# One trunk layer: gated MLP, windowed attention, gated merge and feed-forward

A Trainium2 kernel in Tile, and a series of changes to it. Each change is traced through the code, then its result is given.

The weights stream through the kernel as numbered pieces: `load_to` keeps up to five `wraw` tiles in flight, and `split_to` cuts each piece into a high part on ScalarE and a low part on VectorE for the TensorE products. `begin(i)` loads and splits ahead for piece `i` and runs the tasks that `at` has booked under that number, which places evacuations, transposes and pool changes between the products. Wide groups keep four `C` banks and, from their first shared quad on, four `P` banks, and in a shared quad products of summed activation and weight blocks replace some of the plain products. All PSUM tiles share the tag `bank` with eight slots, and SBUF pools open and close on a left and a right stack as the phases pass. Tile derives the semaphores from the tile accesses, and the code's order under `tc.manual_schedule()` fixes the rest.

## The inputs

The reference program's inputs, by name, type and shape:

~~~text
x: float32 [1, 256, 2048]
norm_mix: float32 [1, 2048]
w_in: float32 [1, 2048, 9216]
gm_ln_g: float32 [1, 1024]
gm_ln_b: float32 [1, 1024]
gm_w_s: float32 [1, 8, 128, 128]
gm_b_s: float32 [1, 8, 128]
na_rpb: float32 [1, 16, 15, 31]
w_branch: float32 [1, 2048, 2048]
w_out: float32 [1, 2048, 2048]
norm_ffn: float32 [1, 2048]
w_up: float32 [1, 2048, 11008]
conv_k: float32 [1, 3, 11008]
conv_b: float32 [1, 11008]
w_down: float32 [1, 5504, 2048]
norm_final: float32 [2048]
~~~

## The kernel

This version passes the check below. Parts that the changes do not touch are left out, as marked.

~~~python
from contextlib import ExitStack
import concourse.bass as bass
import concourse.tile as tile
from concourse import mybir
from concourse._compat import with_exitstack
from concourse.masks import make_identity
F32 = mybir.dt.float32
F32R = mybir.dt.float32r
AF = mybir.ActivationFunctionType
OP = mybir.AluOpType
AX = mybir.AxisListType
PSUM = bass.MemoryType.PSUM
T = 256
D = 2048
NT = T // 128
KD = D // 128
GMW = 1024
GMG = 8
HEADS = 16
NAW = 1024
DFF = 5504
NF = DFF // 128
IN_COLS = 2 * GMW + 3 * NAW + 2 * D
U0, V0, Q0, K0, VA0, GA0, GB0 = 0, 1024, 2048, 3072, 4096, 5120, 7168
RPB_R, RPB_C = 15, 31
NEG = -1e30
ROWS = T // 64
NBLK = 4
WIN = 32
WIN0 = (0, 8, 24, 32)
UNION = 40
HPG = 4
RUN = (ROWS - 1) * RPB_C + WIN
RMS_EPS = 1e-6
LN_EPS = 1e-5
LOAD_AHEAD = 5
SPLIT_AHEAD = 3
WAKE = 17
V_QUADS, V_ORDER = ((5, 6), (0, 1, 6, 7, 8, 9, 10, 11, 12, 13, 2, 3, 4, 5, 14, 15))
VA_QUADS, VA_ORDER = ((2, 4, 6), (6, 7, 0, 1, 2, 3, 10, 11, 4, 5, 14, 15, 12, 13, 8, 9))
X_TURN = ((0, 0), (3, 1), (1, 2), (4, 2), (5, 3), (2, 4), (6, 6), (7, 9))
SPLIT_TO = (3, 4, 4, 7, 8, 8, 11, 12, 12)
STATS_AT, NORM_AT, LN_AT, LATE_AT, ATTN_AT = ((7, 8, 10, 11, 13, 14, 15, 16), 17, 31, 33, 2)
LOAD_ROWS, LOAD_WS, LOAD_LN, LOAD_LATE = ((8, 11, 14, 17), 30, (24, 26, 28), 20)
GELU_AT = (21, 18)
X_SUMS = ((1, 3, 4), (2, 6, 9), (6, 18, 19))
GATE_PAIRS = (2, 4, 6)
GATE_QUADS = ((2, 4, 6), (1, 3, 5))
GATE_ORDER = (tuple(range(16)), (0, 1, 4, 5, 2, 3, 8, 9, 6, 7, 12, 13, 10, 11, 14, 15))
OUT_PAIRS = (3, 5)
OUT_QUADS = ((3, 5), (1, 3))
OUT_ORDER = (tuple(range(16)), (0, 1, 6, 7, 2, 3, 10, 11, 4, 5, 8, 9, 12, 13, 14, 15))
TURN_X2 = (13, 1)
Y_GAP = 224
DOWN_PAIRS = (3, 5, 7, 9, 10, 12, 14, 16, 17, 19)
DOWN_QUADS = (DOWN_PAIRS, (2, 4, 6, 8, 9, 11, 13, 14, 16, 18))
@with_exitstack
def trunk_kernel(ctx, tc, x, x_t, vecs, w_in, ln_g, ln_b, w_st, b_s, rpb, w_branch, w_out, w_up, w_down,
                 norm_final, out):
    nc = tc.nc
    ctx.enter_context(tc.manual_schedule())
    def pool(name, side="left", bufs=1, space=None):
        kw = {} if space is None else {"space": space}
        st = ExitStack()
        p = st.enter_context(tc.tile_pool(name=name, bufs=bufs, side=side, reuse_waits="tile", **kw))
        return p, st
    def keep(name, side="left", bufs=1, space=None):
        p, st = pool(name, side, bufs, space)
        ctx.push(st)
        return p
    psum = keep("psum", bufs=8, space=PSUM)
    const = keep("const")
    wpool = keep("weights")
    tmp = keep("tmp")
    hpool = keep("hT")
    ypool, y_st = pool("yT", "right")
    junk = tmp.tile([128, 512], F32, name="junk")
    def bank():
        return psum.tile([128, 512], F32, name="bank")
    pieces = []
    def plan(src, row0, nk, blocks):
        first = len(pieces)
        for k in range(0, nk, 2):
            pieces.append((src, row0 + k * 128, min(2, nk - k), blocks, 128 * src.shape[-1]))
        return first
    def plan_wide(src, row0, order, c0):
        first = len(pieces)
        for k in order:
            pieces.append((src, row0 + k * 128, 2, (c0, 512, 1, 0), 512))
        return first
    raw, split_t = {}, {}
    whole, units = {}, {}
    n_loaded = [0]
    n_split = [0]
    def load_to(n):
        while n_loaded[0] < min(n, len(pieces)):
# ... lines 97 to 102 left out
            w = wpool.tile([128, 2, 512], F32, name="wraw", bufs=LOAD_AHEAD)
# ... lines 104 to 107 left out
            elif nb == 1:
                nc.sync.dma_start(
                    w[:, :kn, :cn],
                    bass.AP(tensor=src.tensor, offset=src.offset + r0 * ld + c0,
                            ap=[[ld, 128], [step, kn], [1, cn]]))
            else:
                for b in range(nb):
                    nc.sync.dma_start(
# ... lines 116 to 121 left out
    def split_to(n):
        while n_split[0] < min(n, len(pieces)):
# ... lines 124 to 127 left out
            h = wpool.tile([128, 2, 512], F32R, name="whi", bufs=SPLIT_AHEAD + 1)
            l = wpool.tile([128, 2, 512], F32R, name="wlo", bufs=SPLIT_AHEAD + 1)
            m = cn * nb
            def part(k):
                nc.scalar.activation(h[:, k, :m], w[:, k, :m], AF.Copy)
                nc.vector.tensor_sub(l[:, k, :m], w[:, k, :m], h[:, k, :m].bitcast(F32))
# ... lines 134 to 147 left out
    def at(i, f):
        tasks.setdefault(i, []).append(f)
    cur = [0]
    def run_tasks(i):
        while tasks.get(i):
            tasks[i].pop(0)()
    def begin(i):
        cur[0] = i
        load_to(i + LOAD_AHEAD)
        if i < len(SPLIT_TO):
            run_tasks(i)
            split_to(SPLIT_TO[i])
        else:
            split_to(i + SPLIT_AHEAD + 1)
            run_tasks(i)
    def natural(src, row0, nk, c0, cn, acts, done):
        n0 = plan(src, row0, nk, (c0, cn, 1, 0))
        return ("nat", n0, nk, cn, acts, done)
    def stationary(src, row0, nk, c0, cn, nb, cs, acts, done):
        n0 = plan(src, row0, nk, (c0, cn, nb, cs))
        return ("ws", n0, nk, cn * nb, acts, done)
# ... lines 169 to 171 left out
        def high(k):
            for b, p in enumerate(ps):
                nc.tensor.matmul(p, h[:, k - k0, b * 128:(b + 1) * 128], acts(k), start=k == 0, stop=k == nk - 1)
        def low(k):
            for b, p in enumerate(ps):
                nc.tensor.matmul(p[:, :T], l[:, k - k0, b * 128:(b + 1) * 128], acts(k)[:, 0, :],
                                 start=False, stop=False)
# ... lines 179 to 202 left out
    def run_group(g, by_block=0):
        kind, n0, nk, m, acts, done = g
        nblk = NT if kind == "nat" else m // 128
        n1 = n0 + (nk + 1) // 2
        ps = None
        for i in range(n0, n1 - by_block):
            begin(i)
            h, l = split_t.pop(i)
            if ps is None:
                ps = [bank() for _ in range(nblk)]
            if kind == "ws":
                spread_products(g, ps, i, h, l)
                continue
            for b in range(nblk):
                products(g, ps, i, b, h, l)
        if not by_block:
            done(ps, n1)
            return
        for b in range(nblk):
            for i in range(n1 - by_block, n1):
                if b == 0:
                    begin(i)
                products(g, ps, i, b, *split_t[i])
            done(ps, b)
    def wide(src, row0, order, c0, acts, quads, room, done, sums=None, odd=None, stored=None, split_room=None):
        n0 = plan_wide(src, row0, order, c0)
        boxes = {}
        for n, q in enumerate(quads):
            i = n0 + 2 * q
            own = odd if odd and n % 2 else split_room or room
            whole[i] = whole[i + 1] = None
            units[i], units[i + 1] = 1, 2
            b = boxes[q] = {}
            if stored:
                b["acts"] = {}
                at(i - 4, lambda b=b, k=order[2 * q]: stored(k // 2, b["acts"]))
            else:
                b["acts"] = sums[order[2 * q]]
            at(i - 3, lambda i=i, b=b: weight_sums(i, b, room))
            at(i - 2, lambda b=b, own=own: weight_sums_split(b, own))
        return ("wide", n0, order, acts, quads, boxes, done)
    def sum_acts_at(i, j, box, pair, room, name, early=False):
        at(i, lambda: act_sums(pair(), box, room, early))
        at(j, lambda: act_sums_split(box, room, name))
    def triple(p, x, h, l, st, sp):
        xh, xl = x
        nc.tensor.matmul(p, xh, h, start=st, stop=False)
        nc.tensor.matmul(p, xl, h, start=False, stop=False)
        nc.tensor.matmul(p, xh, l, start=False, stop=sp)
    def act_blocks(w, a11, a21, a12, a22):
        s3, n1, p2, s4 = (w[:, n * 128:(n + 1) * 128] for n in range(4))
        nc.vector.tensor_sub(s3, a11, a21)
        nc.vector.tensor_sub(n1, a22, a21)
        nc.vector.tensor_add(p2, n1, a11)
        nc.vector.tensor_sub(s4, a12, p2)
    def act_sums(a, box, room, early):
        w = room("f", F32)
        f = w[:, 0].rearrange("p (k t) -> p k t", k=2)
        if early:
            for kk in range(2):
                nc.scalar.activation(f[:, kk], xr[:, 2 * a + kk], AF.Copy, scale=gmix[:, 2 * a + kk:2 * a + kk + 1])
        else:
            nc.vector.tensor_add(f, a[:, :, 0, :].bitcast(F32), a[:, :, 1, :].bitcast(F32))
        act_blocks(w[:, 1], *(f[:, k, t * 128:(t + 1) * 128] for k in range(2) for t in range(2)))
        box["w"] = w
    def act_sums_split(box, room, name):
        w = box.pop("w")
        o = room(name, F32R)
        nc.scalar.activation(o[:, 0], w[:, 1], AF.Copy)
        nc.vector.tensor_sub(o[:, 1], w[:, 1], o[:, 0].bitcast(F32))
        box["s"] = sums_of(o)
    def sums_of(o):
        return [(o[:, 0, n * 128:(n + 1) * 128], o[:, 1, n * 128:(n + 1) * 128]) for n in range(4)]
    def weight_sums(i, box, room):
        r0, r1 = whole.pop(i), whole.pop(i + 1)
        t13, t24 = room("t13", F32), room("t24", F32)
        nc.vector.tensor_add(t13[:, 0], r0[:, 0], r0[:, 1])
        nc.vector.tensor_add(t24[:, 1], t13[:, 0], r1[:, 1])
        nc.vector.tensor_add(t13[:, 1], r0[:, 1], r1[:, 1])
        nc.vector.tensor_add(t24[:, 0], r1[:, 0], t24[:, 1])
        box["w"] = (t13, t24)
    def weight_sums_split(box, room):
        u = []
        for name, t in zip(("13", "24"), box.pop("w")):
            h, l = room("h" + name, F32R), room("l" + name, F32R)
            nc.scalar.activation(h, t, AF.Copy)
            nc.vector.tensor_sub(l, t, h.bitcast(F32))
            u.append((h, l))
        box["t"] = {1: [x[:, 0] for x in u[0]], 3: [x[:, 1] for x in u[0]],
                    2: [x[:, 1] for x in u[1]], 4: [x[:, 0] for x in u[1]]}
    def run_wide(g, tail=0):
        kind, n0, order, acts, quads, boxes, done = g
        n1 = n0 + len(order)
        P = C = None
        def x_of(k, t):
            a = acts(k)
            return a[:, 0, t * 128:(t + 1) * 128], a[:, 1, t * 128:(t + 1) * 128]
        def plain(i, t, c):
            h, l = split_t[i]
            triple(C[t][c], x_of(order[i - n0], t), h[:, c], l[:, c], i == n0, i == n1 - 1)
        for i in range(n0, n1 - tail):
            begin(i)
            q, r = divmod(i - n0, 2)
            if C is None:
                c = [bank() for _ in range(4)]
                C = [c[:2], c[2:]]
            if q not in quads:
                for t, c in ((0, 0), (0, 1), (1, 0), (1, 1)) if i > 1 else ((0, 0), (1, 0), (0, 1), (1, 1)):
                    plain(i, t, c)
                split_t.pop(i)
                continue
            st, sp = q == quads[0], q == quads[-1]
            k, k1 = order[2 * q:2 * q + 2]
            if r == 0:
                if st:
                    P = [bank() for _ in range(4)]
                (h0, l0), (h1, l1) = split_t[i], split_t[i + 1]
                triple(P[0], x_of(k, 0), h0[:, 0], l0[:, 0], st, sp)
                triple(C[0][0], x_of(k1, 0), h1[:, 0], l1[:, 0], False, False)
                triple(C[0][1], boxes[q]["acts"]["s"][3], h1[:, 1], l1[:, 1], False, False)
                split_t.pop(i)
                split_t.pop(i + 1)
                continue
            S, W = boxes[q]["acts"]["s"], boxes[q]["t"]
            triple(P[1], S[1], *W[1], st, sp)
            triple(P[3], S[0], *W[3], st, sp)
            triple(P[2], S[2], *W[2], st, sp)
            triple(C[1][0], x_of(k1, 1), *W[4], False, False)
            if sp:
                done[0](P, i)
        if not tail:
            done[1](C, n1)
            return
        for t in range(NT):
            for c in range(2):
                for i in range(n1 - tail, n1):
                    if t == 0 and c == 0:
                        begin(i)
                    plain(i, t, c)
                done[1](C, t, c)
    def finish_tasks():
        i = cur[0] + 1
        while any(tasks.values()):
            run_tasks(i)
            i += 1
    ident = const.tile([128, 128], F32)
    make_identity(nc, ident)
    xin, xin_st = pool("xin")
    xs = xin.tile([128, NT, D], F32)
    xr = xin.tile([128, KD, T], F32, name="xr")
    def load_x(c0, n):
        nc.sync.dma_start(xs[:, :, c0:c0 + n],
                          bass.AP(tensor=x.tensor, offset=x.offset + c0, ap=[[D, 128], [128 * D, NT], [1, n]]))
    def load_xt(k, n, queue=None):
        (queue or nc.sync).dma_start(xr[:, k:k + n], x_t[:, k:k + n])
    gmix = const.tile([128, KD], F32)
    gffn = const.tile([128, KD], F32)
    ck = const.tile([128, 4, 2 * NF], F32)
    nc.scalar.dma_start(gmix, vecs[:, 0:KD])
    load_xt(1, 1, nc.scalar)
    def load_late():
        nc.sync.dma_start(gffn, vecs[:, KD:2 * KD])
        nc.sync.dma_start(ck.rearrange("p a b -> p (a b)"), vecs[:, 2 * KD:])
    def load_ws():
        nc.sync.dma_start(gm_pool["wsT"], w_st)
    one = const.tile([128, 1], F32)
    nc.vector.memset(one, 1.0)
    def sqrt_ready():
        nc.scalar.activation(one, one, AF.Sqrt)
    sqrt_ready()
    wake = bank()
    def keep_awake(n):
        for _ in range(n):
            nc.tensor.transpose(wake[:, :128], ident, ident)
    keep_awake(WAKE)
    def rstd(name, ssum, n, eps):
        w = ssum.shape[-1]
        a = const.tile([128, w], F32, name=name + "_a")
        r = const.tile([128, w], F32, name=name + "_r")
        s = const.tile([128, w], F32, name=name + "_s")
        nc.vector.tensor_scalar(a, ssum, 1.0 / n, float(eps), op0=OP.mult, op1=OP.add)
        nc.scalar.activation(s, a, AF.Sqrt)
        nc.vector.reciprocal(r, s)
        nc.vector.tensor_mul(s, r, r)
        nc.vector.tensor_mul(s, s, a)
        nc.vector.tensor_scalar(s, s, -0.5, 1.5, op0=OP.mult, op1=OP.add)
        nc.vector.tensor_mul(r, r, s)
        return r
    def bcast_cols(r):
        rb = const.tile([128, T], F32, name="rb")
        p = bank()
        for t in range(NT):
            nc.tensor.matmul(p[:, t * 128:(t + 1) * 128], r[:, t:t + 1].to_broadcast([128, 128]), ident,
                             start=True, stop=True)
        nc.scalar.activation(rb, p[:, :T], AF.Copy)
        return rb
# ... lines 399 to 408 left out
    def split_plain(p, dst):
        nc.scalar.activation(dst[:, 0, :], p, AF.Copy)
        nc.vector.tensor_sub(dst[:, 1, :], p, dst[:, 0, :].bitcast(F32))
    def new_pair(p, name):
        t = p.tile([128, 2, 2, T], F32R, name=name)
        pair_of[p, name] = t
        return [t[:, kk] for kk in range(2)]
# ... lines 416 to 419 left out
    def x_split(k):
        a, g = xT[k], gmix[:, k:k + 1]
        nc.scalar.activation(a[:, 0, :], xr[:, k], AF.Copy, scale=g)
        nc.vector.scalar_tensor_tensor(a[:, 1, :], xr[:, k], g, a[:, 0, :].bitcast(F32), op0=OP.mult, op1=OP.subtract)
    def x_chunk(c):
        for k in (2 * c, 2 * c + 1):
            x_split(k)
    yT = []
    first_rooms = ("t13", "t24", "h13", "h24", "l13", "l24", "s0", "s1", "s2")
    def first_room(name, dt):
        return ypool.tile([128, 2, 512], dt, name=f"y{first_rooms.index('t13' if name == 'f' else name)}")
    def open_y():
        for k in range(KD // 2):
            yT.extend(new_pair(ypool, f"y{k}"))
        ypool.tile([128, Y_GAP // 4], F32, name="gap")
# ... lines 435 to 445 left out
    def add_sums(ps, x):
        for t in range(NT):
            for c in range(2):
                (nc.vector.tensor_sub if c else nc.vector.tensor_add)(x[t][c], ps[t][c], x[t][c])
    def ev_v_sums(P, i):
        def go():
            v = gm_pool["v"] = [gm_pool["p"].tile([128, GMW], F32, name=f"vg{t}") for t in range(NT)]
            gm_pool["v4"] = [[v[t][:, c * 512:(c + 1) * 512] for c in range(2)] for t in range(NT)]
            post_sums(P, gm_pool["v4"], junk)
        at(i + 1, go)
    def ev_v(ps, i):
        add_sums(ps, gm_pool["v4"])
        su = gm_pool["sum"] = const.tile([128, NT], F32, name="vsum")
        def gelu(t):
            v = gm_pool["v"][t]
            nc.scalar.activation(v, v, AF.Gelu_apprx_tanh, scale=st1["r"][:, t:t + 1], accum_out=su[:, t:t + 1])
# ... lines 462 to 464 left out
    def ln_stats():
        i = cur[0]
        nm = const.tile([128, NT], F32, name="nmu")
        s2 = const.tile([128, NT], F32, name="vs2")
        s4 = const.tile([128, NT, 2], F32, name="vs4")
        nr = const.tile([128, NT], F32, name="nmr")
# ... lines 471 to 473 left out
        def squares(t):
            for c in range(2):
                nc.scalar.activation(junk, gm_pool["v"][t][:, c * 512:(c + 1) * 512], AF.Square,
                                     bias=nm[:, t:t + 1], accum_out=s4[:, t, c:c + 1])
        def scale():
            nc.vector.tensor_add(s2, s4[:, :, 0], s4[:, :, 1])
            box["r"] = rstd("ln", s2, GMW, LN_EPS)
            nc.vector.tensor_mul(nr, nm, box["r"])
        def normal(t):
            v = gm_pool["v"][t]
            nc.scalar.activation(v, v, AF.Identity, scale=box["r"][:, t:t + 1], bias=nr[:, t:t + 1])
        def affine(t):
            v = gm_pool["v"][t]
            nc.vector.tensor_mul(v, v, gm_pool["g"])
            nc.vector.tensor_add(v, v, gm_pool["b"])
# ... lines 489 to 494 left out
    def ev_u(j):
        def done(ps, i):
            G = gm_pool["p"]
            if j == 0:
                gm_pool["u"] = [G.tile([128, T], F32, name=f"u{b}") for b in range(8)]
# ... lines 500 to 502 left out
            def act():
                for b in range(4):
                    nc.scalar.activation(gm_pool["u"][j * 4 + b], us[b], AF.Gelu_apprx_tanh)
# ... lines 506 to 509 left out
    def combine(ps):
        outs = []
        bs = []
        for p in ps:
            t = tmp.tile([128, T], F32, name="tb", bufs=3)
            nc.scalar.activation(t, p[:, T:], AF.Copy)
            a = tmp.tile([128, T], F32, name="ta", bufs=6)
# ... lines 517 to 519 left out
    def mix(g):
# ... lines 521 to 524 left out
        y = gm_pool["p"].tile([128, T], F32, name="ya", bufs=1)
# ... lines 526 to 530 left out
    def ev_va_sums(P, i):
        def go():
            va = at_pool["va"] = [first_room(n, F32) for n in ("t13", "t24")]
            at_pool["va4"] = [[v[:, c] for c in range(2)] for v in va]
            post_sums(P, at_pool["va4"], junk)
        at(i + 1, go)
# ... lines 537 to 539 left out
        def scale():
            for t in range(NT):
                nc.scalar.activation(va[t], va[t], AF.Copy, scale=st1["r"][:, t:t + 1])
        def windows(r):
            for b in range(NBLK):
                c0 = (r % 2) * 64 + WIN0[b]
                nc.gpsimd.dma_start(at_pool["v"][r * WIN:(r + 1) * WIN, b, :],
                                    va[r // 2][c0:c0 + WIN].rearrange("p a b -> p (a b)"))
# ... lines 548 to 551 left out
    def in_blocks(t):
        return t.rearrange("p (r b c) -> p b c r", r=ROWS, b=NBLK)[:, :, ::-1, ::-1]
    def packed(t):
        return t.rearrange("p (b c r) -> p b c r", b=NBLK, r=ROWS)
    def ev_qk(j):
        def done(ps, i):
            a = combine(ps)
            rows_of = (slice(0, 64), slice(64, 128))
            def spread(b):
                A = at_pool["p"]
                q, k, hp = a[b], a[2 + b], 2 * j + b
                KL = at_pool["kl"]
                nc.vector.tensor_mul(q, q, st1["rb"])
                nc.vector.tensor_mul(k, k, st1["rb"])
                Q, K = [], []
                for s in range(2):
                    own, oth = rows_of[s], rows_of[1 - s]
                    qs = A.tile([128, T], F32R, name=f"qs{s}")
                    ks = A.tile([128, T], F32R, name=f"ks{s}")
# ... lines 571 to 582 left out
    def bias_start(i, g):
        A = at_pool["p"]
        runs = []
        def load(b, r):
            t, half = divmod(b, 2)
            if b % 2 == 0 and r == 0:
                runs.append(A.tile([128, HPG, 128], F32, name=f"run{t}"))
# ... lines 590 to 603 left out
            def select(dst, src, n, side):
                sign, base, k0, k1 = side
                nc.gpsimd.affine_select(out=dst[:, :, k0:k1], in_=src[:, :, k0:k1] if src is dst else src,
                                        pattern=[[0, n], [4 * sign, k1 - k0]], compare_op=OP.is_ge, fill=NEG,
                                        base=base + 4 * sign * k0, channel_multiplier=sign)
# ... lines 609 to 615 left out
        def mask(t):
            if t == 0:
                at_pool["bias", g] = A.tile([128, NT, HPG, 128], F32, name="bias")
            for b in (2 * t, 2 * t + 1):
                keep_window(b)
# ... lines 621 to 624 left out
    def attend(hp, i):
        A = at_pool["p"]
        box = {}
        def scores():
            Q, K, KL = at_pool.pop(("qk", hp))
# ... lines 630 to 637 left out
            sc = A.tile([128, 2, NT, 128], F32, name="sc", bufs=2)
# ... lines 639 to 647 left out
            mx = const.tile([128, 2, NT], F32, name="mx", bufs=2)
            sm = const.tile([128, 2, NT], F32, name="sm", bufs=2)
# ... lines 650 to 660 left out
        def weigh():
            sc, sm = box["p"], box["sm"]
            for s in range(2):
                for t in range(NT):
                    nc.vector.tensor_scalar(sc[:, s, t, :], sc[:, s, t, :], sm[:, s, t:t + 1], None, op0=OP.mult)
        def turn():
            sc = box["p"]
            pT = A.tile([128, 2, NT, 128], F32, name="pT", bufs=1)
# ... lines 669 to 673 left out
            nc.scalar.activation(pT.rearrange("p a b c -> p (a b c)"), pp, AF.Copy)
            box["pT"] = pT
        def apply():
            pT = box["pT"]
            pp = bank()
            for b in range(NBLK):
# ... lines 680 to 692 left out
        at(i + 8, apply)
    mg = {}
    def gate_tile(br):
        mg["t", br] = mg["p"].tile([128, NT, 1024], F32, name=f"g{br}")
    def ev_gate(br, j):
        def done(ps, i):
            if j == 0:
                gate_tile(br)
            g = mg[br, j] = mg["t", br][:, :, j * 512:(j + 1) * 512]
            for t in range(NT):
                nc.scalar.activation(g[:, t, :], ps[t], AF.Sigmoid, scale=st1["r"][:, t:t + 1])
        return done
    def ev_gate_sums(br):
        def done(P, i):
            def go():
                gate_tile(br)
                mg["x", br] = [[mg["t", br][:, t, c * 512:(c + 1) * 512] for c in range(2)] for t in range(NT)]
                post_sums(P, mg["x", br], junk)
            at(i + 1, go)
        return done
    def ev_gate_wide(br):
        def done(ps, i):
            g = mg["t", br]
            add_sums(ps, mg["x", br])
            def sigmoid():
                for t in range(NT):
                    nc.scalar.activation(g[:, t, :], g[:, t, :], AF.Sigmoid, scale=st1["r"][:, t:t + 1])
            at(i + 1, sigmoid)
            for c in range(2):
                mg[br, 2 + c] = g[:, :, c * 512:(c + 1) * 512]
        return done
    def ev_branch(br, j):
        def done(ps, i):
            g = mg[br, j]
            for t in range(NT):
                nc.vector.tensor_mul(g[:, t, :], ps[t], g[:, t, :])
            if br == 1:
                for t in range(NT):
                    nc.vector.tensor_add(g[:, t, :], g[:, t, :], mg[0, j][:, t, :])
                at(i + 2, lambda: turn_m(j))
        return done
    def open_m(half):
        p, mg["m_st", half] = pool(f"mT{half}")
        for c in range(half * 4, half * 4 + 4):
            mg["mT"] += new_pair(p, f"m{c}")
            mg["pairs"].append(pair_of[p, f"m{c}"])
    mg["mT"], mg["pairs"] = [], []
    def turn_m(j):
        if j == 2:
            open_m(1)
        g = mg[1, j]
        for k2 in range(2):
            p = bank()
            for kk in range(2):
                c = k2 * 2 + kk
                for t in range(NT):
                    nc.tensor.transpose(p[:, kk * T + t * 128:kk * T + (t + 1) * 128],
                                        g[:, t, c * 128:(c + 1) * 128], ident)
            k = j * 4 + k2 * 2
            split_pair(p, mg["mT"][k:k + 2], None)
    rs = {}
    def ev_sums(j, room):
        def done(P, i):
            x2 = rs["x2"]
            p1, p5, p6, p7 = P
            x11, x12, x21, x22 = (x2[:, t, c * 512:(c + 1) * 512] for t in range(2) for c in (j, j + 1))
            m = {}
            def first_half():
                ab, cd = room("t13", F32), room("t24", F32)
                m["v"], m["u3"], m["w"] = cd[:, 0], cd[:, 1], ab[:, 0]
                nc.scalar.activation(ab[:, 0], p1, AF.Copy)
                nc.vector.tensor_add(x11, p1, x11)
                nc.vector.tensor_sub(ab[:, 1], ab[:, 0], p6)
                nc.vector.tensor_add(m["v"], p5, ab[:, 1])
                nc.vector.tensor_add(m["u3"], p7, ab[:, 1])
                nc.vector.tensor_add(m["w"], p5, m["u3"])
            def second_half():
                nc.vector.tensor_sub(x12, x12, m["v"])
                nc.vector.tensor_add(x21, x21, m["u3"])
                nc.vector.tensor_sub(x22, x22, m["w"])
            at(i + 1, first_half)
            at(i + 2, second_half)
        return done
    def load_residual(j):
        nc.gpsimd.dma_start(rs["x2"][:, :, j * 512:(j + 1) * 512],
                            bass.AP(tensor=x.tensor, offset=x.offset + j * 512,
                                    ap=[[D, 128], [128 * D, NT], [1, 512]]))
    def ev_out(g):
        def done(ps, i):
            x2 = rs["x2"]
            for t in range(NT):
                for c in range(2):
                    v = x2[:, t, (2 * g + c) * 512:(2 * g + c + 1) * 512]
                    nc.vector.tensor_add(v, ps[t][c], v)
            def squares(j):
                for t in range(NT):
                    nc.scalar.activation(junk, x2[:, t, j * 512:(j + 1) * 512], AF.Square,
                                         accum_out=rs["ss"][:, t, j:j + 1])
            for c in range(2):
                at(i + TURN_X2[g] + c, lambda j=2 * g + c: turn_x2(j))
                at(i + 3 + c, lambda j=2 * g + c: squares(j))
            if g == 1:
                at(i + 5, norm2)
        return done
    def norm2():
        s = const.tile([128, NT], F32, name="ss2")
        nc.vector.tensor_reduce(s, rs["ss"], axis=AX.X, op=OP.add)
        r = rstd("n2", s, D, RMS_EPS)
        at(cur[0] + 3, lambda: rs.__setitem__("rb", bcast_cols(r)))
# ... lines 802 to 814 left out
    def ev_up(f0, nb):
        def done(ps, i):
# ... lines 817 to 819 left out
            for p in ps:
                t = tmp.tile([128, T], F32, name="tb", bufs=3)
                nc.scalar.activation(t, p[:, T:], AF.Copy)
                u = tmp.tile([128, T], F32, name="ta", bufs=6)
                nc.vector.tensor_add(u, p[:, :T], t)
                a.append(u)
            def conv(b):
                c = []
                for u, ch in ((a[b], f0 + b), (a[n + b], NF + f0 + b)):
                    nc.vector.tensor_mul(u, u, rs["rb"])
                    v = ff["p"].tile([128, T], F32, name="tc", bufs=4)
# ... lines 831 to 846 left out
            def sums():
                own["w"] = ff["more"].tile([128, 512], F32, name="sw")
                act_blocks(own["w"], *(own[k][:, t * 128:(t + 1) * 128] for k in range(2) for t in range(2)))
            def sums_split():
                o = ff["more"].tile([128, 2, 512], F32R, name="so")
                split_plain(own["w"], o)
                nc.gpsimd.dma_start(ff["kept"][f0 // 2], o.bitcast(F32))
# ... lines 854 to 858 left out
    def add_down(p, t, j):
        x2 = rs["x2"]
        c = slice(j * 512, (j + 1) * 512)
        nc.vector.tensor_add(x2[:, t, c], p, x2[:, t, c])
    def square_columns(t, j):
        nc.scalar.activation(junk, rs["x2"][:, t, j * 512:(j + 1) * 512], AF.Square,
                             accum_out=fin["ss"][:, t, j:j + 1])
    def scale_columns(t, j):
        c = rs["x2"][:, t, j * 512:(j + 1) * 512]
        nc.vector.tensor_mul(c, c, fin["g", j])
# ... lines 869 to 872 left out
        def squares(j):
            for t in range(NT):
                square_columns(t, j)
        def columns(j):
            for t in range(NT):
                scale_columns(t, j)
            at(cur[0] + 3, fin["load"])
# ... lines 880 to 882 left out
    def finish_start():
        fin["part"] = const.tile([128, NT], F32, name="part")
        nc.vector.tensor_reduce(fin["part"], fin["ss"][:, :, 0:2], axis=AX.X, op=OP.add)
        nc.vector.tensor_scalar(fin["part"], fin["part"], 1.0 / D, RMS_EPS, op0=OP.mult, op1=OP.add)
    def finish(ps, t, c):
        x2 = rs["x2"]
        add_down(ps[t][c], t, 2 + c)
        square_columns(t, 2 + c)
        if c == 0:
            fin["y", t] = hpool.tile([128, 2, 512], F32, name=f"h{t}")
# ... lines 893 to 898 left out
        a, r, q, e, pt, both = (const.tile([128, 1], F32, name=f"{n}3{t}") for n in "arqepb")
        nc.vector.tensor_scalar(pt, fin["ss"][:, t, 2:3], 1.0 / D, fin["part"][:, t:t + 1], op0=OP.mult, op1=OP.add)
        nc.vector.tensor_scalar(a, fin["ss"][:, t, 3:4], 1.0 / D, pt, op0=OP.mult, op1=OP.add)
        nc.scalar.activation(q, a, AF.Sqrt)
        nc.vector.reciprocal(r, q)
        nc.vector.scalar_tensor_tensor(e, r, r, a, op0=OP.mult, op1=OP.mult)
        nc.vector.tensor_scalar(e, e, -0.5, 1.5, op0=OP.mult, op1=OP.add)
        def write():
            on_act = (3,) if t else (1, 3)
            cuts = (0, 256, 768, 1024, 1536, 2048)
            for n in (0, 1, 2, 3, 4):
                v = x2[:, t, cuts[n]:cuts[n + 1]]
                u = y[:, n - 3] if n > 2 else v
                if n in on_act:
                    nc.scalar.activation(v, u, AF.Copy, scale=both)
                else:
                    nc.vector.tensor_scalar(v, u, r, e, op0=OP.mult, op1=OP.mult)
                if n == 0:
                    nc.vector.tensor_mul(both, r, e)
            for n in (0, 1, 2, 3, 4):
                (nc.scalar if n == 3 else nc.sync).dma_start(out[0, t * 128:(t + 1) * 128, cuts[n]:cuts[n + 1]],
                                                             x2[:, t, cuts[n]:cuts[n + 1]])
        if t:
            write()
        else:
            fin["out"] = write
    w_in2 = w_in[0]
    w_br, w_o, w_u, w_d = w_branch[0], w_out[0], w_up[0], w_down[0]
    xt = lambda k: xT[k]
    s_room = {}
    def sums_room(name, dt):
        return s_room["p"].tile([128, 2, 512], dt, name=name)
    def odd_room(name, dt):
        return s_room["odd"].tile([128, 2, 512], dt, name=name)
    first_sums = {2 * q: {} for q, _, _ in X_SUMS}
    g_v = wide(w_in2, 0, V_ORDER, V0, xt, V_QUADS, first_room, (ev_v_sums, ev_v), first_sums,
               odd_room)
    g_va = wide(w_in2, 0, VA_ORDER, VA0, xt, VA_QUADS, first_room, (ev_va_sums, ev_va), first_sums)
    for n, (q, i, j) in enumerate(X_SUMS):
        sum_acts_at(i, j, first_sums[2 * q], lambda q=q: q,
                    lambda name, dt, i=i: first_room("s2" if name == "f" and i < 9 else name, dt), f"s{n}", True)
    g_u = [stationary(w_in2, 0, KD, U0 + j * 512, 512, 1, 0, xt, ev_u(j)) for j in range(2)]
    def g_qk(j):
        return stationary(w_in2, 0, KD, Q0 + j * 256, 256, 2, K0 - Q0, xt, ev_qk(j))
    def g_gate(br, j):
        return natural(w_in2, 0, KD, (GA0, GB0)[br] + j * 512, 512, xt, ev_gate(br, j))
    def g_branch(br, j):
        return natural(w_br, br * 1024, 8, j * 512, 512, lambda k: yT[br * 8 + k], ev_branch(br, j))
    g_at = [g_qk(0), g_gate(0, 0), g_qk(1), g_gate(1, 0), g_qk(2), g_gate(0, 1), g_qk(3), g_gate(1, 1),
            g_branch(0, 0), g_branch(0, 1)]
    g_m = [g_branch(1, 0), g_branch(1, 1)]
    x_sums, m_sums = ({2 * q: {} for q in qs} for qs in (GATE_PAIRS, OUT_PAIRS))
    g_gw = [wide(w_in2, 0, GATE_ORDER[br], (GA0, GB0)[br] + 1024, xt, GATE_QUADS[br], sums_room,
                 (ev_gate_sums(br), ev_gate_wide(br)), x_sums) for br in range(2)]
    g_m2 = [g_branch(br, j) for j in (2, 3) for br in range(2)]
    g_o = [wide(w_o, 0, OUT_ORDER[g], g * 1024, lambda k: mg["mT"][k], OUT_QUADS[g], sums_room,
                (ev_sums(2 * g, sums_room), ev_out(g)), m_sums) for g in range(2)]
    for n, q in enumerate(GATE_PAIRS):
        i = g_gw[0][1] - 3 + 3 * n
        sum_acts_at(i, i + 1, x_sums[2 * q], lambda q=q: x_pairs[q], sums_room, f"s{n}")
    for n, q in enumerate(OUT_PAIRS):
        i = g_o[0][1] + 3 + 3 * n
        sum_acts_at(i, i + 1, m_sums[2 * q], lambda q=q: mg["pairs"][q], sums_room, f"s{n}")
    g_up = []
    for f in range(0, NF, 2):
        nb = min(2, NF - f)
        g_up.append(stationary(w_u, 0, KD, f * 128, nb * 128, 2, DFF, lambda k: rs["h", k], ev_up(f, nb)))
    h_room = {n: f"h{i}" for i, n in enumerate(("t13", "t24", "h13", "h24", "l13", "l24", "s0", "s1"))}
    def down_room(name, dt):
        return hpool.tile([128, 2, 512], dt, name=h_room[name])
    def both_rooms(name, dt):
        n = ff[name] = ff.get(name, -1) + 1
        return (ff["twice"] if n % 2 else hpool).tile([128, 2, 512], dt, name=h_room[name])
    def stored(pair, box):
        n = ff["turn"] = ff.get("turn", -1) + 1
        o = down_room(f"s{n % 2}", F32R)
        nc.gpsimd.dma_start(o.bitcast(F32), ff["kept"][pair])
        box["s"] = sums_of(o)
    def down_order(g):
        free = [p for p in range(NF // 2) if p not in DOWN_PAIRS]
        kept = list(DOWN_PAIRS)
        pairs = [(kept if q in DOWN_QUADS[g] else free).pop(0) for q in range(NF // 2)]
        return tuple(2 * p + kk for p in pairs for kk in range(2)) + (NF - 1,)
    g_dn = [wide(w_d, 0, down_order(g), g * 1024, lambda k: ff["a"][k], DOWN_QUADS[g], down_room,
                 (ev_sums(2 * g, down_room), ev_down if g == 0 else finish), stored=stored, split_room=both_rooms) for g in range(2)]
    dram = keep("dram", space=bass.MemoryType.DRAM)
    ff["kept"] = {p: dram.tile([128, 2, 512], F32, name=f"sums{p}") for p in DOWN_PAIRS}
    preload[0] = [lambda: load_xt(0, 1)]
    for n, (c, _) in enumerate(X_TURN[1:]):
        preload[n + 2] = [lambda c=c: load_xt(2 * c, 2)]
    for n, i in enumerate(LOAD_ROWS):
        preload.setdefault(i, []).append(lambda n=n: load_x(512 * n, 512))
    at(0, lambda: x_split(0))
    at(0, lambda: split_to(1))
    for c, i in X_TURN[1:]:
        at(i, lambda c=c: x_chunk(c))
    xsq = const.tile([128, NT, 4], F32)
    def x_stats(c, t):
        nc.scalar.activation(junk, xs[:, t, c * 512:(c + 1) * 512], AF.Square, accum_out=xsq[:, t, c:c + 1])
    def x_norm():
        s = const.tile([128, NT], F32, name="ss1")
        nc.vector.tensor_reduce(s, xsq, axis=AX.X, op=OP.add)
        r = rstd("n1", s, D, RMS_EPS)
        st1["r"] = r
    for n, i in enumerate(STATS_AT):
        at(i, lambda n=n: x_stats(*divmod(n, 2)))
    at(NORM_AT, x_norm)
    at(LATE_AT, lambda: st1.__setitem__("rb", bcast_cols(st1["r"])))
    G, G_st = pool("gmlp", "right")
    gm_pool["p"] = G
    gm_pool["wsT"] = G.tile([128, GMG, 128], F32, name="wsT")
    gm_pool["g"] = G.tile([128, GMW], F32, name="lng")
    gm_pool["b"] = G.tile([128, GMW], F32, name="lnb")
    gm_pool["bs"] = G.tile([128, GMG, 128], F32, name="bsb")
    preload[LOAD_WS] = [load_ws]
    for n, (dst, src) in enumerate(((gm_pool["g"], ln_g), (gm_pool["b"], ln_b),
                                    (gm_pool["bs"].rearrange("p a b -> p (a b)"), b_s))):
        preload[LOAD_LN[n]] = [lambda dst=dst, src=src: nc.sync.dma_start(
            dst, bass.AP(tensor=src.tensor, offset=src.offset, ap=[[0, 128], [1, GMW]]))]
    preload.setdefault(LOAD_LATE, []).append(load_late)
    def open_attn():
        xin_st.close()
        A, at_pool["st"] = pool("attn")
        at_pool["p"] = A
        at_pool["kl"] = [A.tile([128, T], F32R, name=f"kl{s}") for s in range(2)]
        for s in range(2):
            nc.gpsimd.memset(at_pool["kl"][s][(1 - s) * 64:(2 - s) * 64].bitcast(F32), 0.0)
        at_pool["v"] = A.tile([128, NBLK, NAW], F32, name="vw")
        bias_start(g_u[1][1] + 2, 0)
    at(g_u[0][1] + ATTN_AT, open_attn)
    s_room["odd"], odd_st = pool("odd")
    at(g_v[1] + 15, odd_st.close)
    run_wide(g_v)
# ... lines 1032 to 1035 left out
    G_st.close()
    mg["p"], mg_st = pool("merge", "right")
    for g in g_at[1:]:
        run_group(g)
    run_group(g_m[0])
    assert at_pool["done"] == HEADS // 2
    at_pool["st"].close()
    open_m(0)
    s_room["p"], s_st = pool("sums")
    for g in g_m[1:]:
        run_group(g)
    for g in g_gw:
        run_wide(g)
    s_st.close()
    for g in g_m2:
        run_group(g)
    rs["ss"] = const.tile([128, NT, 4], F32, name="ss_2")
    def open_x2():
        mg_st.close()
        y_st.close()
        xp, xp_st = pool("x2", "right")
        ctx.push(xp_st)
        rs["x2"] = xp.tile([128, NT, D], F32, name="x2")
        s_room["p"], s_room["st"] = pool("sums")
        for j in range(4):
            load_residual(j)
    at(g_o[0][1] + 2, open_x2)
    for g in g_o:
        run_wide(g)
    s_room["st"].close()
    for half in (1, 0):
        mg["m_st", half].close()
    fa, fa_st = pool("act")
    ctx.push(fa_st)
    ff["ap"] = [fa.tile([128, min(2, NF - k), 2, T], F32R, name=f"a{k // 2}") for k in range(0, NF, 2)]
    ff["a"] = [ff["ap"][k // 2][:, k % 2] for k in range(NF)]
    ff["more"], more_st = pool("more")
    fc = {}
    def open_conv():
        ff["p"], fc["st"] = pool("conv", "right")
    at(g_up[0][1] + 3, open_conv)
    for g in g_up:
        run_group(g)
    def open_twice():
        more_st.close()
        ff["twice"], twice_st = pool("twice")
        ctx.push(twice_st)
    at(g_dn[0][1] + 3, open_twice)
    def open_fin():
        fc["st"].close()
        fin["p"], fin_st = pool("fin", "right")
        ctx.push(fin_st)
        for _ in range(2):
            load_fin()
    fin["ss"] = const.tile([128, NT, 4], F32, name="ss_3")
    at(g_dn[0][1] + 6, open_fin)
    def load_fin():
        j = fin["next"] = fin.get("next", -1) + 1
        fin["g", j] = fin["p"].tile([128, 512], F32, name="gfin", bufs=2)
        nc.gpsimd.dma_start(fin["g", j], bass.AP(tensor=norm_final.tensor, offset=norm_final.offset + j * 512,
                                                 ap=[[0, 128], [1, 512]]))
    fin["load"] = load_fin
# ... lines 1098 to 1102 left out
_INS = ['x', 'x_t', 'vecs', 'w_in', 'gm_ln_g', 'gm_ln_b', 'w_st', 'gm_b_s', 'na_rpb', 'w_branch', 'w_out', 'w_up',
        'w_down', 'norm_final']
_OUTS = [((1, 256, 2048), 'float32')]
def kernel(**inputs):
# ... lines 1107 to 1110 left out
    from concourse.bass_utils import run_bass_kernel_spmd as _run
    nc = _bacc.Bacc("TRN2", target_bir_lowering=False, num_devices=1, dynamic_dma_scratch_size=2048)
    arrays, args = {}, []
    def columns(name):
        return _np.asarray(inputs[name]).reshape(-1, 128).T
# ... lines 1116 to 1119 left out
    for name in _INS:
        a = _np.ascontiguousarray(laid[name])
        arrays[f"in_{name}_dram"] = a
        args.append(nc.dram_tensor(f"in_{name}_dram", a.shape, _mybir.dt.from_np(a.dtype), kind="ExternalInput").ap())
    for i, (shape, dtype) in enumerate(_OUTS):
        dt = _mybir.dt.from_np(_np.dtype(dtype))
        args.append(nc.dram_tensor(f"out_{i}_dram", shape, dt, kind="ExternalOutput").ap())
# ... lines 1127 to 1132 left out
~~~

## The check

Each version is built for the chip and then run in the instruction-level simulator with its race detector on. The run must end, and the outputs must be finite and agree with the reference within bounds. A version can fail by a data race (a PSUM bank conflict among them), a semaphore race, a deadlock, NaN or inf, wrong values, a read of memory that it has not written, or a refusal by the build. The simulator fills memory that was never written with NaN and refuses most reads of bytes that still belong to an earlier tile. Tile gives a tile its slot at its first write; tiles of one tag take their slots in the order in which the code first writes them, while other ready work may be reordered; a deadlock over slots is found when the kernel is built.

## Change 1, to the kernel above

~~~diff
--- before.py
+++ after.py
@@ -270,7 +270,7 @@
         o = room(name, F32R)
         nc.scalar.activation(o[:, 0], w[:, 1], AF.Copy)
         nc.vector.tensor_sub(o[:, 1], w[:, 1], o[:, 0].bitcast(F32))
-        box["s"] = sums_of(o)
+        box["s"], box["tile"] = sums_of(o), o
     def sums_of(o):
         return [(o[:, 0, n * 128:(n + 1) * 128], o[:, 1, n * 128:(n + 1) * 128]) for n in range(4)]
     def weight_sums(i, box, room):
@@ -729,7 +729,7 @@
             if br == 1:
                 for t in range(NT):
                     nc.vector.tensor_add(g[:, t, :], g[:, t, :], mg[0, j][:, t, :])
-                at(i + 2, lambda: turn_m(j))
+                at(g_m2[0][1] + 3 if j == 1 else i + 2, lambda: turn_m(j))
         return done
     def open_m(half):
         p, mg["m_st", half] = pool(f"mT{half}")
~~~

The change stores the split tile in `box["tile"]` in `act_sums_split` and moves `turn_m(1)` from `i + 2` to `g_m2[0][1] + 3`. Two things are to be checked: whether `mT[4]` to `mT[7]` are written before `g_o` and `m_sums` read them, and whether `turn_m(1)` reads its `g1` tile before `ev_gate_sums(1)` first writes the next tile of that tag.

`g_gw` owns pieces 128 to 159, `g_m2` 160 to 175, and `g_o` begins at 176. `turn_m(1)` now runs in `begin(163)` and fills `mT[4]` to `mT[7]`; `g_o` reads from 176 and its sums from 179, so that place holds.

`GATE_QUADS[1]` ends with quad 5, so `go` runs in `begin(156)`. There `gate_tile(1)` makes a second `g1`, which `post_sums` must fill because `add_sums` reads its views after piece 159. The tag has one slot, held by the tile that `turn_m(1)` has yet to read.

`post_sums` reads PSUM, so the blocked write sits on ScalarE or VectorE, both strict FIFO by the Trainium skill's PSUM page. Piece 160 is split in `begin(157)`, behind that write, and its `h` and `l` need both engines. TensorE therefore cannot do pieces 160 to 162, and the transposes stand behind them. Unsplit pieces 160 to 164 keep all five `wraw` slots, and the load of 165 waits. The write waits for the transposes, they wait for the split, and the split waits for the write.

Verdict: it deadlocks.

Result: the version deadlocked.

~~~text
DeadlockException: Deadlock detected!
Tile g1_4683 (needed by I-4684, InstActivation from kernel.py::441) is waiting for a slot of tag 'g1' (without tag= or offset=, a tile's tag is its name) of pool 'merge' (bufs=1); all of that tag's slots are held by g1_2547.
Tile wraw_4780 (needed by I-4781, InstDMACopy from kernel.py::109) is waiting for a slot of tag 'wraw' (without tag= or offset=, a tile's tag is its name) of pool 'weights' (bufs=5); all of that tag's slots are held by wraw_4677, wraw_4701, wraw_4719, wraw_4737, wraw_4760.
If the tiles on a line above must be live at the same time, raise bufs= for their tag or give some of them another tag.
  line 1127, in kernel: with _tile.TileContext(nc) as tc:
~~~

## Change 2, to the kernel above

~~~diff
--- before.py
+++ after.py
@@ -47,9 +47,9 @@
 GATE_PAIRS = (2, 4, 6)
 GATE_QUADS = ((2, 4, 6), (1, 3, 5))
 GATE_ORDER = (tuple(range(16)), (0, 1, 4, 5, 2, 3, 8, 9, 6, 7, 12, 13, 10, 11, 14, 15))
-OUT_PAIRS = (3, 5)
-OUT_QUADS = ((3, 5), (1, 3))
-OUT_ORDER = (tuple(range(16)), (0, 1, 6, 7, 2, 3, 10, 11, 4, 5, 8, 9, 12, 13, 14, 15))
+OUT_PAIRS = (0, 1, 2)
+OUT_QUADS = ((0, 2, 4), (1, 3, 5))
+OUT_ORDER = ((0, 1, 6, 7, 2, 3, 8, 9, 4, 5, 10, 11, 12, 13, 14, 15), (6, 7, 0, 1, 8, 9, 2, 3, 10, 11, 4, 5, 12, 13, 14, 15))
 TURN_X2 = (13, 1)
 Y_GAP = 224
 DOWN_PAIRS = (3, 5, 7, 9, 10, 12, 14, 16, 17, 19)
@@ -738,8 +738,6 @@
             mg["pairs"].append(pair_of[p, f"m{c}"])
     mg["mT"], mg["pairs"] = [], []
     def turn_m(j):
-        if j == 2:
-            open_m(1)
         g = mg[1, j]
         for k2 in range(2):
             p = bank()
@@ -957,8 +955,9 @@
         i = g_gw[0][1] - 3 + 3 * n
         sum_acts_at(i, i + 1, x_sums[2 * q], lambda q=q: x_pairs[q], sums_room, f"s{n}")
     for n, q in enumerate(OUT_PAIRS):
-        i = g_o[0][1] + 3 + 3 * n
-        sum_acts_at(i, i + 1, m_sums[2 * q], lambda q=q: mg["pairs"][q], sums_room, f"s{n}")
+        i = g_m2[0][1] + 2 + 3 * n
+        sum_acts_at(i, i + 1, m_sums[2 * q], lambda q=q: mg["pairs"][q],
+                    lambda name, dt: sums_room("l24" if name == "f" else name, dt), f"s{n}")
     g_up = []
     for f in range(0, NF, 2):
         nb = min(2, NF - f)
@@ -1047,6 +1046,8 @@
     for g in g_gw:
         run_wide(g)
     s_st.close()
+    open_m(1)
+    s_room["p"], s_room["st"] = pool("sums")
     for g in g_m2:
         run_group(g)
     rs["ss"] = const.tile([128, NT, 4], F32, name="ss_2")
@@ -1056,7 +1057,6 @@
         xp, xp_st = pool("x2", "right")
         ctx.push(xp_st)
         rs["x2"] = xp.tile([128, NT, D], F32, name="x2")
-        s_room["p"], s_room["st"] = pool("sums")
         for j in range(4):
             load_residual(j)
     at(g_o[0][1] + 2, open_x2)
~~~

The change gives the output projection three shared pairs with new quads and orders, and opens `mT1` and `sums` before `g_m2`. Two things are to be checked: whether the first product into each `C` bank of `run_wide(g_o[0])` carries `start=True`, and whether `mT0`, `mT1` and `sums` fit beside the right-side pools while `g_m2` runs.

`g_o[0]` has `n0` = 176, and its quad 0 is pieces 176 and 177. At 176 the loop makes four fresh `C` tiles and enters the quad branch. `P[0]` gets `st`, but `triple(C[0][0], x_of(k1, 0), h1[:, 0], l1[:, 0], False, False)` is the first product into its bank. `plain` starts a bank only when `i == n0`, and piece 176 never reaches `plain`, so no `C` bank is started at all.

The eight `bank` slots have all served earlier groups. By the Trainium skill's PSUM page, a matmul without the first flag adds wherever the written bit is set. The product at 176 thus reads bytes of an earlier `bank` tile. A chip would add those old sums into the output.

The room is no obstacle. `mT0` and `mT1` take 16,384 bytes each and `sums` nine names of 4,096, or 36,864. With `weights`, `tmp`, `hT`, `yT` and `merge` that is 220,384 of 229,376 bytes.

Verdict: it reads memory that it has not written, or goes out of bounds.

Result: the version read memory that it had not written, or went out of bounds.

~~~text
RuntimeError: Attempt to read data for psum tensor bank_5164 (id: 129) accessed memory that's potentially conflicting with
  - bank_4882 (line 79, id: 122)
~~~

## Change 3, to the kernel above

~~~diff
--- before.py
+++ after.py
@@ -44,9 +44,10 @@
 LOAD_ROWS, LOAD_WS, LOAD_LN, LOAD_LATE = ((8, 11, 14, 17), 30, (24, 26, 28), 20)
 GELU_AT = (21, 18)
 X_SUMS = ((1, 3, 4), (2, 6, 9), (6, 18, 19))
-GATE_PAIRS = (2, 4, 6)
-GATE_QUADS = ((2, 4, 6), (1, 3, 5))
-GATE_ORDER = (tuple(range(16)), (0, 1, 4, 5, 2, 3, 8, 9, 6, 7, 12, 13, 10, 11, 14, 15))
+GATE_KEPT, GATE_MADE = (1, 2, 6), 4
+GATE_QUADS = ((0, 2, 4, 6), (2, 4, 6))
+GATE_ORDER = ((2, 3, 0, 1, 4, 5, 6, 7, 12, 13, 10, 11, 8, 9, 14, 15), (0, 1, 6, 7, 2, 3, 10, 11, 4, 5, 14, 15, 12, 13, 8, 9))
+KEEP_AT = (22, 25, 29)
 OUT_PAIRS = (3, 5)
 OUT_QUADS = ((3, 5), (1, 3))
 OUT_ORDER = (tuple(range(16)), (0, 1, 6, 7, 2, 3, 10, 11, 4, 5, 8, 9, 12, 13, 14, 15))
@@ -270,7 +271,7 @@
         o = room(name, F32R)
         nc.scalar.activation(o[:, 0], w[:, 1], AF.Copy)
         nc.vector.tensor_sub(o[:, 1], w[:, 1], o[:, 0].bitcast(F32))
-        box["s"] = sums_of(o)
+        box["s"], box["tile"] = sums_of(o), o
     def sums_of(o):
         return [(o[:, 0, n * 128:(n + 1) * 128], o[:, 1, n * 128:(n + 1) * 128]) for n in range(4)]
     def weight_sums(i, box, room):
@@ -294,12 +295,17 @@
         kind, n0, order, acts, quads, boxes, done = g
         n1 = n0 + len(order)
         P = C = None
+        begun = set()
+        def first(t, c):
+            new = (t, c) not in begun
+            begun.add((t, c))
+            return new
         def x_of(k, t):
             a = acts(k)
             return a[:, 0, t * 128:(t + 1) * 128], a[:, 1, t * 128:(t + 1) * 128]
         def plain(i, t, c):
             h, l = split_t[i]
-            triple(C[t][c], x_of(order[i - n0], t), h[:, c], l[:, c], i == n0, i == n1 - 1)
+            triple(C[t][c], x_of(order[i - n0], t), h[:, c], l[:, c], first(t, c), i == n1 - 1)
         for i in range(n0, n1 - tail):
             begin(i)
             q, r = divmod(i - n0, 2)
@@ -318,8 +324,8 @@
                     P = [bank() for _ in range(4)]
                 (h0, l0), (h1, l1) = split_t[i], split_t[i + 1]
                 triple(P[0], x_of(k, 0), h0[:, 0], l0[:, 0], st, sp)
-                triple(C[0][0], x_of(k1, 0), h1[:, 0], l1[:, 0], False, False)
-                triple(C[0][1], boxes[q]["acts"]["s"][3], h1[:, 1], l1[:, 1], False, False)
+                triple(C[0][0], x_of(k1, 0), h1[:, 0], l1[:, 0], first(0, 0), False)
+                triple(C[0][1], boxes[q]["acts"]["s"][3], h1[:, 1], l1[:, 1], first(0, 1), False)
                 split_t.pop(i)
                 split_t.pop(i + 1)
                 continue
@@ -327,7 +333,7 @@
             triple(P[1], S[1], *W[1], st, sp)
             triple(P[3], S[0], *W[3], st, sp)
             triple(P[2], S[2], *W[2], st, sp)
-            triple(C[1][0], x_of(k1, 1), *W[4], False, False)
+            triple(C[1][0], x_of(k1, 1), *W[4], first(1, 0), False)
             if sp:
                 done[0](P, i)
         if not tail:
@@ -729,7 +735,7 @@
             if br == 1:
                 for t in range(NT):
                     nc.vector.tensor_add(g[:, t, :], g[:, t, :], mg[0, j][:, t, :])
-                at(i + 2, lambda: turn_m(j))
+                at(g_gw[1][1] + 2 if j == 1 else i + 2, lambda: turn_m(j))
         return done
     def open_m(half):
         p, mg["m_st", half] = pool(f"mT{half}")
@@ -947,15 +953,24 @@
     g_at = [g_qk(0), g_gate(0, 0), g_qk(1), g_gate(1, 0), g_qk(2), g_gate(0, 1), g_qk(3), g_gate(1, 1),
             g_branch(0, 0), g_branch(0, 1)]
     g_m = [g_branch(1, 0), g_branch(1, 1)]
-    x_sums, m_sums = ({2 * q: {} for q in qs} for qs in (GATE_PAIRS, OUT_PAIRS))
+    x_sums, m_sums = ({2 * q: {} for q in qs} for qs in (GATE_KEPT + (GATE_MADE,), OUT_PAIRS))
     g_gw = [wide(w_in2, 0, GATE_ORDER[br], (GA0, GB0)[br] + 1024, xt, GATE_QUADS[br], sums_room,
                  (ev_gate_sums(br), ev_gate_wide(br)), x_sums) for br in range(2)]
     g_m2 = [g_branch(br, j) for j in (2, 3) for br in range(2)]
     g_o = [wide(w_o, 0, OUT_ORDER[g], g * 1024, lambda k: mg["mT"][k], OUT_QUADS[g], sums_room,
                 (ev_sums(2 * g, sums_room), ev_out(g)), m_sums) for g in range(2)]
-    for n, q in enumerate(GATE_PAIRS):
-        i = g_gw[0][1] - 3 + 3 * n
-        sum_acts_at(i, i + 1, x_sums[2 * q], lambda q=q: x_pairs[q], sums_room, f"s{n}")
+    dram = keep("dram", space=bass.MemoryType.DRAM)
+    x_kept = {q: dram.tile([128, 2, 512], F32, name=f"xsums{q}") for q in GATE_KEPT}
+    def keep_sums(q):
+        nc.gpsimd.dma_start(x_kept[q], first_sums[2 * q]["tile"].bitcast(F32))
+    def kept_sums(n, q):
+        o = sums_room(f"s{n}", F32R)
+        nc.gpsimd.dma_start(o.bitcast(F32), x_kept[q])
+        x_sums[2 * q]["s"] = sums_of(o)
+    for n, q in enumerate(GATE_KEPT):
+        at(KEEP_AT[n], lambda q=q: keep_sums(q))
+        at(g_gw[0][1] - 4 + n, lambda n=n, q=q: kept_sums(n, q))
+    sum_acts_at(g_gw[0][1] - 1, g_gw[0][1] + 1, x_sums[2 * GATE_MADE], lambda: x_pairs[GATE_MADE], sums_room, "s3")
     for n, q in enumerate(OUT_PAIRS):
         i = g_o[0][1] + 3 + 3 * n
         sum_acts_at(i, i + 1, m_sums[2 * q], lambda q=q: mg["pairs"][q], sums_room, f"s{n}")
@@ -981,7 +996,6 @@
         return tuple(2 * p + kk for p in pairs for kk in range(2)) + (NF - 1,)
     g_dn = [wide(w_d, 0, down_order(g), g * 1024, lambda k: ff["a"][k], DOWN_QUADS[g], down_room,
                  (ev_sums(2 * g, down_room), ev_down if g == 0 else finish), stored=stored, split_room=both_rooms) for g in range(2)]
-    dram = keep("dram", space=bass.MemoryType.DRAM)
     ff["kept"] = {p: dram.tile([128, 2, 512], F32, name=f"sums{p}") for p in DOWN_PAIRS}
     preload[0] = [lambda: load_xt(0, 1)]
     for n, (c, _) in enumerate(X_TURN[1:]):
~~~

The change keeps three early activation sums in DRAM for the wide gates, lets quad 0 be shared, tracks first products with `first`, and moves `turn_m(1)`. Two things are to be checked: whether `first_sums` tiles still hold their sums when `keep_sums` copies them, and whether each `C` bank gets `start=True` on exactly its first product.

`X_SUMS` books the splits at 4, 9 and 19, into `s0`, `s1` and `s2`, which are tags `y6`, `y7` and `y8`. `y8` also serves as `f` at 3 and 6, but the splits at 4 and 9 have read those tiles before `s2` is written. `keep_sums` runs at 22, 25 and 29. From 20 to 29 `first_room` is asked only for `t13` to `l24`, tags `y0` to `y5`. A later tile of `y6` to `y8` gets the slot only once the copy has read it. The copies return at 124, 125 and 126, after `sums` opens and before quad 0 at 128.

`begun` is new in every `run_wide` call. In `g_gw[0]`, piece 128 gives `first(0, 0)` and `first(0, 1)` true, and piece 129 gives `first(1, 0)` true. `C[1][1]` has no product in a quad, so `plain` starts it at 130. Every later call finds its pair in the set. `g_gw[1]` has no quad 0, so `plain` starts all four banks at 144. Each bank is started once, on its first product.

Verdict: it passes the check.

Result: the version passed the check.

## Change 4, to the kernel above

~~~diff
--- before.py
+++ after.py
@@ -47,9 +47,9 @@
 GATE_PAIRS = (2, 4, 6)
 GATE_QUADS = ((2, 4, 6), (1, 3, 5))
 GATE_ORDER = (tuple(range(16)), (0, 1, 4, 5, 2, 3, 8, 9, 6, 7, 12, 13, 10, 11, 14, 15))
-OUT_PAIRS = (3, 5)
-OUT_QUADS = ((3, 5), (1, 3))
-OUT_ORDER = (tuple(range(16)), (0, 1, 6, 7, 2, 3, 10, 11, 4, 5, 8, 9, 12, 13, 14, 15))
+OUT_PAIRS = (0, 1, 2)
+OUT_QUADS = ((1, 3, 5), (1, 3, 5))
+OUT_ORDER = ((6, 7, 0, 1, 8, 9, 2, 3, 10, 11, 4, 5, 12, 13, 14, 15),) * 2
 TURN_X2 = (13, 1)
 Y_GAP = 224
 DOWN_PAIRS = (3, 5, 7, 9, 10, 12, 14, 16, 17, 19)
@@ -738,8 +738,6 @@
             mg["pairs"].append(pair_of[p, f"m{c}"])
     mg["mT"], mg["pairs"] = [], []
     def turn_m(j):
-        if j == 2:
-            open_m(1)
         g = mg[1, j]
         for k2 in range(2):
             p = bank()
@@ -957,8 +955,9 @@
         i = g_gw[0][1] - 3 + 3 * n
         sum_acts_at(i, i + 1, x_sums[2 * q], lambda q=q: x_pairs[q], sums_room, f"s{n}")
     for n, q in enumerate(OUT_PAIRS):
-        i = g_o[0][1] + 3 + 3 * n
-        sum_acts_at(i, i + 1, m_sums[2 * q], lambda q=q: mg["pairs"][q], sums_room, f"s{n}")
+        i = g_m2[0][1] + 2 + 3 * n
+        sum_acts_at(i, i + 1, m_sums[2 * q], lambda q=q: mg["pairs"][q],
+                    lambda name, dt: sums_room("l24" if name == "f" else name, dt), f"s{n}")
     g_up = []
     for f in range(0, NF, 2):
         nb = min(2, NF - f)
@@ -1047,6 +1046,8 @@
     for g in g_gw:
         run_wide(g)
     s_st.close()
+    open_m(1)
+    s_room["p"], s_room["st"] = pool("sums")
     for g in g_m2:
         run_group(g)
     rs["ss"] = const.tile([128, NT, 4], F32, name="ss_2")
@@ -1056,7 +1057,6 @@
         xp, xp_st = pool("x2", "right")
         ctx.push(xp_st)
         rs["x2"] = xp.tile([128, NT, D], F32, name="x2")
-        s_room["p"], s_room["st"] = pool("sums")
         for j in range(4):
             load_residual(j)
     at(g_o[0][1] + 2, open_x2)
~~~

The change gives both output groups quads (1, 3, 5) over pairs 0, 1 and 2, and opens `mT1` and `sums` before `g_m2`. Two things are to be checked: whether `mT0`, `mT1` and `sums` fit beside the pools still open during `g_m2`, and whether each `l24` tile used as `f` is released before `weight_sums_split` needs that slot.

While `g_m2` runs, the left side holds `weights` with 13 tiles of 4,096 bytes, `tmp` with 11,264 bytes, `hT` with 32,768, `mT0` and `mT1` with 16,384 each, and `sums` with nine names, 36,864. The right side holds `yT` with 36,864 plus the 224-byte gap and `merge` with 16,384. That is 220,384 bytes. The Trainium skill's SBUF page gives 229,376 per partition; the build reserves 2,048 for DMA scratch, which leaves about 6,800 for `const`, whose large tiles are `ck`, `rb` and `ident`, together 2,912.

The three `f` tiles take `l24` at 162, 165 and 168, and `act_sums_split` reads them at 163, 166 and 169. `weight_sums_split` first asks for `l24` at 176, two pieces before quad 1 at 178, so the slot is free each time.

Pairs 0, 1 and 2 lie in `mT[0]` to `mT[5]`, turned at 126 and 130. `order[2]`, `order[6]` and `order[10]` are 0, 2 and 4, the keys of `m_sums`. Piece 176 is plain, so all four `C` banks start there.

Verdict: it passes the check.

Result: the version passed the check.

## Change 5, on top of change 3

~~~diff
--- before.py
+++ after.py
@@ -324,8 +324,8 @@
                     P = [bank() for _ in range(4)]
                 (h0, l0), (h1, l1) = split_t[i], split_t[i + 1]
                 triple(P[0], x_of(k, 0), h0[:, 0], l0[:, 0], st, sp)
-                triple(C[0][0], x_of(k1, 0), h1[:, 0], l1[:, 0], first(0, 0), False)
-                triple(C[0][1], boxes[q]["acts"]["s"][3], h1[:, 1], l1[:, 1], first(0, 1), False)
+                triple(C[0][0], x_of(k1, 0), h1[:, 0], l1[:, 0], False, False)
+                triple(C[0][1], boxes[q]["acts"]["s"][3], h1[:, 1], l1[:, 1], False, False)
                 split_t.pop(i)
                 split_t.pop(i + 1)
                 continue
~~~

The change passes `False` instead of `first(0, 0)` and `first(0, 1)` as the start flag of two quad products in `run_wide`. Two things are to be checked: whether the first product of `g_gw[0]` into `C[0][0]` and `C[0][1]` carries `start=True`, and whether no later call of `plain` starts those banks again after quad 0 has added to them.

In the version it starts from, `GATE_QUADS[0]` begins with quad 0, so piece 128 opens `g_gw[0]` in the quad branch with four fresh `C` tiles. The first product into `C[0][0]` is `triple(C[0][0], x_of(k1, 0), h1[:, 0], l1[:, 0], False, False)`, and the first into `C[0][1]` is the line after it. Neither carries a start. The eight `bank` slots have served the branch groups and `turn_m(0)` before, so the product into `C[0][0]` adds to bytes that belong to an earlier `bank` tile. That read is refused at piece 128.

The other place holds a second fault. Since `first(0, 0)` and `first(0, 1)` are no longer called at 128, the pairs are missing from `begun` when `plain` runs at 130. There `first(t, c)` returns true for both, and the two banks are started afresh, which throws away the quad's products. This comes two pieces after the unstarted product, so the stale read is met first. On a chip, the restart would lose those products from the gate's sums.

Verdict: it reads memory that it has not written, or goes out of bounds.

Result: the version read memory that it had not written, or went out of bounds.

~~~text
RuntimeError: Attempt to read data for psum tensor bank_4090 (id: 101) accessed memory that's potentially conflicting with
  - bank_3906 (line 80, id: 96)
~~~

## Change 6, on top of change 3

~~~diff
--- before.py
+++ after.py
@@ -45,8 +45,8 @@
 GELU_AT = (21, 18)
 X_SUMS = ((1, 3, 4), (2, 6, 9), (6, 18, 19))
 GATE_KEPT, GATE_MADE = (1, 2, 6), 4
-GATE_QUADS = ((0, 2, 4, 6), (2, 4, 6))
-GATE_ORDER = ((2, 3, 0, 1, 4, 5, 6, 7, 12, 13, 10, 11, 8, 9, 14, 15), (0, 1, 6, 7, 2, 3, 10, 11, 4, 5, 14, 15, 12, 13, 8, 9))
+GATE_QUADS = ((0, 2, 4, 6), (1, 3, 5))
+GATE_ORDER = ((2, 3, 0, 1, 4, 5, 6, 7, 12, 13, 10, 11, 8, 9, 14, 15), (0, 1, 2, 3, 6, 7, 4, 5, 10, 11, 12, 13, 8, 9, 14, 15))
 KEEP_AT = (22, 25, 29)
 OUT_PAIRS = (3, 5)
 OUT_QUADS = ((3, 5), (1, 3))
~~~

The change moves the second wide gate's quads to (1, 3, 5) and reorders its `GATE_ORDER` entry. Two things are to be checked: whether `order[2 * q]` at each new quad selects the `x_sums` entry for that quad's two row blocks, and whether `bank` slots suffice for `turn_m(1)` and the `P` tiles at `g_gw[1][1] + 2`.

The second entry of `GATE_ORDER` is now (0, 1, 2, 3, 6, 7, 4, 5, 10, 11, 12, 13, 8, 9, 14, 15). Quad 1 gives `order[2]` = 2 with partner 3, quad 3 gives `order[6]` = 4 with 5, and quad 5 gives `order[10]` = 12 with 13. `x_sums` has keys 2, 4, 12 and 8, so the lookups find pairs 1, 2 and 6, loaded at 124, 125 and 126 into `s0`, `s1` and `s2`. `sums` stays open until both wide gates have run. All sixteen row blocks appear once.

`g_gw[1]` starts at 144, a plain piece, where its four `C` tiles take four slots and are started. The slots of `g_gw[0]` are given up by `go` at 142 and by `add_sums` after 143. In `begin(146)` the two tiles of `turn_m(1)` make six. `P[0]` at 146 and `P[1]` at 147 make eight. `P[3]` and `P[2]` take the two slots that the earlier `split_pair` calls free, and those calls need no `P` product. `go` makes the next `g1` at 156, ten pieces after `turn_m(1)` has read the old one.

Verdict: it passes the check.

Result: the version passed the check.

## Change 7, on top of change 3

~~~diff
--- before.py
+++ after.py
@@ -333,7 +333,7 @@
             triple(P[1], S[1], *W[1], st, sp)
             triple(P[3], S[0], *W[3], st, sp)
             triple(P[2], S[2], *W[2], st, sp)
-            triple(C[1][0], x_of(k1, 1), *W[4], first(1, 0), False)
+            triple(C[1][0], x_of(k1, 1), *W[4], False, False)
             if sp:
                 done[0](P, i)
         if not tail:
~~~

The change passes `False` instead of `first(1, 0)` as the start flag of the quad product into `C[1][0]` in `run_wide`. Two things are to be checked: whether no later call of `plain` starts `C[1][0]` again after quad 0 of `g_gw[0]` has added to it, and whether the first product into that bank carries `start=True`.

In the version it starts from, quad 0 of `g_gw[0]` is pieces 128 and 129, and piece 130 is the first that reaches `plain`. `begun` then holds (0, 0) and (0, 1) only, because the quad line for `C[1][0]` no longer calls `first`. `plain(130, 1, 0)` therefore gets true and starts `C[1][0]` again, which discards the quad's product. This place is broken, but it lies one piece after the next.

At 129 the branch for `r` = 1 runs `triple(C[1][0], x_of(k1, 1), *W[4], False, False)`. Piece 128 has written only `P[0]`, `C[0][0]` and `C[0][1]`, so this is the first product into that bank, and none of its three matmuls has a start. The eight `bank` slots have all been used by earlier groups. The matmul adds to what the slot holds, which reads bytes of an earlier `bank` tile and is refused. `C[0][0]` and `C[0][1]` had their start at 128, so `C[1][0]` is the first bank to fail.

Verdict: it reads memory that it has not written, or goes out of bounds.

Result: the version read memory that it had not written, or went out of bounds.

~~~text
RuntimeError: Attempt to read data for psum tensor bank_4092 (id: 103) accessed memory that's potentially conflicting with
  - bank_3970 (line 80, id: 97)
~~~

## Change 8, on top of change 3

~~~diff
--- before.py
+++ after.py
@@ -735,7 +735,7 @@
             if br == 1:
                 for t in range(NT):
                     nc.vector.tensor_add(g[:, t, :], g[:, t, :], mg[0, j][:, t, :])
-                at(g_gw[1][1] + 2 if j == 1 else i + 2, lambda: turn_m(j))
+                at(i + 2, lambda: turn_m(j))
         return done
     def open_m(half):
         p, mg["m_st", half] = pool(f"mT{half}")
~~~

The change moves `turn_m(1)` back from `g_gw[1][1] + 2` to `i + 2`, which falls inside `g_gw[0]`. Two things are to be checked: whether a `bank` slot comes free for each transpose tile of `turn_m(1)` while `g_gw[0]` holds its `P` and `C` tiles, and whether `turn_m(1)` reads `g1` before that tag is next written.

`g_branch(1, 1)` ends with `i` = 128, so `turn_m(1)` runs in `begin(130)`, before the products of that piece. The first writes into `bank` up to there are, in order, `P[0]`, `C[0][0]` and `C[0][1]` at 128, then `P[1]`, `P[3]`, `P[2]` and `C[1][0]` at 129. That is seven of eight slots, because `C[1][1]` has no product in quad 0 and a slot is given at the first write. The first transpose tile takes the eighth. Its `split_pair` moves it to `mT` and frees the slot for the second tile, and the second `split_pair` frees it for `C[1][1]`, first written by `plain` at 130. Each of these waits for a step that is earlier in the code, and neither `split_pair` needs a product of piece 130, so no circle forms.

`GATE_QUADS[1]` is (2, 4, 6), whose last quad ends at 157, so `go` makes the next `g1` in `begin(158)`. `turn_m(1)` has read the old tile 28 pieces before. `mT[4]` to `mT[7]` are read no earlier than 176.

Verdict: it passes the check.

Result: the version passed the check.
